# A change to a kernel

A Trainium2 kernel in Tile. Each change is traced through the code before it is run; then its result is given, and at the end why.

## The inputs

From the reference program:

~~~python
D_MODEL = 1024
BATCH = 1
SEQ = 512
DEPTH = 2
D_MIX = 2 * D_MODEL
GROUP_W = D_MIX // 4
CHUNK = 128
Q_BLOCK = 128
ROPE_THETA = 10000.0
EPS = 1e-6
NEG_INF = -1e30
RET_HEADS = 4
RET_DK = 64
RET_DV = GROUP_W // RET_HEADS
DIFF_HEADS = 4
DIFF_DK = 64
DIFF_DV = GROUP_W // DIFF_HEADS
SSD_HEAD_DIM = 64
SSD_HEADS = GROUP_W // SSD_HEAD_DIM
SSD_GROUPS = 2
SSD_STATE = 128
SSD_CONV = 4
SSD_XBC = GROUP_W + 2 * SSD_GROUPS * SSD_STATE
MLSTM_HEADS = 4
MLSTM_DH = GROUP_W // MLSTM_HEADS
MLSTM_CONV = 4
RET_COLS = 2 * RET_HEADS * RET_DK + 2 * GROUP_W
DIFF_COLS = 4 * GROUP_W
SSD_COLS = SSD_XBC + SSD_HEADS + GROUP_W
MLSTM_COLS = 2 * GROUP_W + GROUP_W + GROUP_W + 2 * MLSTM_HEADS + GROUP_W
IN_COLS = RET_COLS + DIFF_COLS + SSD_COLS + MLSTM_COLS
kernel_name = 'hymba_style_retention_diffattn_ssd_mlstm'
_first_inputs = setup_inputs
_narrow_inputs = setup_inputs
~~~

## The kernel

This version passes the check below. Parts that the changes do not touch are left out, as marked.

~~~python
import math
import heapq
from contextlib import ExitStack
import numpy as np
import concourse.bass as bass
import concourse.tile as tile
from concourse import bass_utils, mybir
from concourse._compat import with_exitstack
F32 = mybir.dt.float32
F32R = mybir.dt.float32r
BF16 = mybir.dt.bfloat16
AF = mybir.ActivationFunctionType
ALU = mybir.AluOpType
AX = mybir.AxisListType
P = 128
S = 512
D = 1024
NT = S // P
KD = D // P
DEPTH = 2
GW = 512
EPS = 1e-6
NEG = -1e30
RQ, RV, RZ = 0, 512, 1024
DQ, DK, DV, DZ = 1536, 2048, 2560, 3072
XS, BC, DT, SZ = 3584, 4096, 4608, 4616
MQ, MK, MV, MO, MG, MZ = 5128, 5640, 6152, 6664, 7176, 7184
BLOCKS = [("mv", MV), ("mo", MO), ("mq", MQ), ("mk", MK), ("mz", MZ),
# ... lines 29 to 31 left out
BIDX = {n: i for i, (n, _) in enumerate(BLOCKS)}
GROUPS = {"r": 0, "d": 1, "s": 2, "m": 3}
R_GB, R_AL, R_SD, R_LAM = 0, 16, 24, 32
R_W = 32
V_M, V_S, V_D, V_W = 80, 84, 88, 89
ORDER = ["mv", "gates", "mq", "mk", "mlstm", "mo", "mz", "dk", "dq", "diff", "dv", "dz", "m", "xs", "bc", "ssd", "d",
         "rqk", "sz", "rv", "ret", "rz", "s", "r"]
BIG = {"w", "e", "whi", "wlo", "uh", "ul", "bcm", "raw", "z", "ft", "mh", "ml", "qs"}
END = {"cv", "cvh", "nlam", "aneg"}
QS = 4
W = {'norm': 9.0, 'g1': 1.5, 'g2': 7.3, 'g3': 1.8, 'g4': 12.4, 'mB': 1.8, 'mB3': 3.0, 'mC': 1.3, 'mN': 5.0, 'mF': 9.6, 'sB': 10.2,
# ... lines 43 to 45 left out
C_ID, C_TRI, C_TRIL, C_DEC, C_QW, C_KW, C_CC, C_SS, C_SG, C_CD = (
    0, 128, 256, 384, 896, 1152, 1156, 1668, 2180, 2196)
C_W = 2198
def _consts():
# ... lines 50 to 67 left out
    c[:, C_CC:C_CC + S] = np.tile(cos.T, (4, 1))
    c[:, C_SS:C_SS + S] = np.tile(np.concatenate([-sin.T, sin.T], 0), (2, 1))
# ... lines 70 to 72 left out
class Trunk:
    def __init__(self, ctx, tc, aps, dbg=None):
# ... lines 75 to 77 left out
        mk = lambda n, b, **k: ctx.enter_context(tc.tile_pool(name=n, bufs=b, **k))
        self.cp = mk("cp", 1)
# ... lines 80 to 89 left out
        self.done = set()
    def mm(self, out, lhsT, rhs, start=True, stop=True, share=1.0, **kw):
        n = 1
        for d in rhs.shape[1:]:
            n *= d
        self.clk += max(n, 64 if lhsT.dtype == F32 else 256) / 2400.0 * (4 if lhsT.dtype == F32 else 1) * share
        self.nc.tensor.matmul(out, lhsT=lhsT, rhs=rhs, start=start, stop=stop, **kw)
    def tr(self, out, src, ident=None):
        self.clk += 0.107
        self.nc.tensor.transpose(out, src, self.ident if ident is None else ident)
    def later(self, delay, fn):
        self.n += 1
        heapq.heappush(self.heap, (self.clk + delay, self.n, fn))
    def spawn(self, gen, delay=0.0):
        def step():
            for w in gen:
                self.later(w, step)
                return
        self.later(delay, step)
    def due(self):
        while self.heap and self.heap[0][0] <= self.clk:
            heapq.heappop(self.heap)[2]()
    def drive(self, filler):
        for w in filler:
            self.due()
            if w == "wait":
                assert self.heap
                t, _, fn = heapq.heappop(self.heap)
                self.clk = max(self.clk, t)
                fn()
        while self.heap:
            t, _, fn = heapq.heappop(self.heap)
            self.clk = max(self.clk, t)
            fn()
    def wait(self, key):
        while key not in self.done:
            yield "wait"
    def t(self, tag, shape, dt=F32, bufs=None):
        self.n += 1
        pool = self.pool if tag in BIG else self.end if tag in END else self.small
        return pool.tile(shape, dt, tag=tag, name=f"{tag}_{self.n}", bufs=bufs)
    def pg(self):
        return self.t("w", [P, 512], bufs=9)
    def ev(self):
        return self.t("e", [P, 512], bufs=4)
    def sm(self, shape, dt=F32, tag=None, bufs=8):
        w = int(np.prod(shape[1:]))
        tag = tag or ("s4" if w <= 8 else "s64")
        return self.t(tag, shape, dt, bufs=bufs)
    def psum(self, tag="S"):
        self.n += 1
        _, b = heapq.heappop(self.banks)
        p = self.ps.tile([P, 512], F32, tag=f"b{b}", name=f"ps{tag}_{self.n}", bufs=1)
        self.bank[id(p)] = p, b
        return p
    def free(self, *ps, lag=1.0):
        for p in ps:
            q, b = self.bank.pop(id(p))
            assert q is p
            heapq.heappush(self.banks, (self.clk + lag, b))
    def setup(self):
        nc = self.nc
        self.h = [self.hp.tile([P, D], F32, name=f"h{t}") for t in range(NT)]
        row = self.t("raw", [1, D], bufs=2)
        nc.scalar.dma_start(out=row, in_=self.nrm[0:1, :])
        for half in range(2):
            hs = slice(half * 512, (half + 1) * 512)
            nc.sync.dma_start(out=self.h[0][:, hs], in_=self.x[0:P, hs])
        cst = self.cp.tile([P, C_W], F32, name="cst")
        nc.sync.dma_start(out=cst[:, 0:P], in_=self.cst[:, 0:P])
        self.rest = lambda: nc.sync.dma_start(out=cst[:, P:], in_=self.cst[:, P:])
        self.c = lambda o, w, p=P: cst[:p, o:o + w]
        self.ident = self.c(C_ID, P)
        self.ones = self.cp.tile([P, P], F32, name="ones")
        nc.vector.memset(self.ones, 1.0)
        self.nhalf = self.cp.tile([P, 8], F32, name="nhalf")
        nc.vector.memset(self.nhalf, -0.5)
        self.zrow = self.cp.tile([4, P], F32, name="zrow")
        nc.vector.memset(self.zrow, 0.0)
        p = self.psum()
        def warm(n):
            for _ in range(n):
                self.mm(p[:, 0:P], lhsT=self.ones, rhs=self.ones)
        warm(4)
        self.nw = [self.psum() for _ in range(2)]
        for half in range(2):
            self.mm(self.nw[half], lhsT=self.ones[0:1, :], rhs=row[:, half * 512:(half + 1) * 512])
        warm(3)
        self.free(p)
    def setup2(self):
        nc = self.nc
        self.cap = self.cp.tile([P, P], F32, name="cap")
        nc.vector.tensor_scalar(self.cap, self.c(C_TRI, P), 1.0, -NEG, ALU.subtract, ALU.mult)
        self.mlow = self.c(C_TRIL, P)
    def rsqrt(self, out, m, n):
        self.nc.gpsimd.tensor_tensor(out=out, in0=m, in1=self.nhalf[:, :n], op=ALU.pow)
    def bc(self, ap, n):
        return ap.unsqueeze(2).to_broadcast([ap.shape[0], ap.shape[1], n])
    def norm_stats(self, t, cuts=(0, 512, D)):
        nc = self.nc
        n = len(cuts) - 1
        ms = self.sm([P, n])
        e = EPS * D
        for i in range(n):
            w = cuts[i + 1] - cuts[i]
            junk = self.t("e", [P, 512], BF16, bufs=4)
            nc.scalar.activation(junk[:, 0:w], self.h[t][:, cuts[i]:cuts[i + 1]], AF.Square,
                                 accum_out=ms[:, i:i + 1])
            m = self.sm([P, 1])
            if i < n - 1:
                nc.vector.tensor_scalar(m, ms[:, i:i + 1], e, None, ALU.add)
                e = m
            else:
                nc.vector.tensor_scalar(m, ms[:, i:i + 1], e, 1.0 / D, ALU.add, ALU.mult)
        r = self.sm([P, 1])
        self.rsqrt(r, m, 1)
        return r
    def load_nw(self, l, eng):
        self.nw = [self.t("bcm", [P, 512], bufs=2) for _ in range(2)]
        for half in range(2):
            eng.dma_start(out=self.nw[half],
                          in_=self.nrm[l:l + 1, half * 512:(half + 1) * 512].to_broadcast([P, 512]))
    def params(self, l):
        nc = self.nc
        self.l = l
        if l:
            self.load_nw(l, nc.scalar)
        self.loads(l)
        self.spawn(self.params2(l), 12.0)
    def loads(self, l):
        nc = self.nc
        rows = self.t("rows", [P, R_W], bufs=1)
        nc.sync.dma_start(out=rows, in_=self.rows[l:l + 1, 0:R_W].to_broadcast([P, R_W]))
        lam = self.t("w", [P, 256], bufs=9)
        nc.sync.dma_start(out=lam, in_=self.rows[l:l + 1, R_LAM:R_LAM + 256].to_broadcast([P, 256]))
        cv = self.t("cv", [P, V_W], bufs=2)
        nc.sync.dma_start(out=cv, in_=self.convp[l])
        self.prm = rows, lam, cv
    def params2(self, l):
# ... lines 229 to 231 left out
        nc.vector.tensor_scalar(self.cvh, cv[:, 0:V_M].rearrange("p (a b c) -> p a b c", a=2, b=8), 0.5, None, ALU.mult)
        self.rw = lambda o, w: rows[:, o:o + w]
        lam_init = 0.8 - 0.6 * math.exp(-0.3 * l)
        nc.vector.tensor_scalar(cv[:, V_D:V_W], cv[:, V_D:V_W], 0.5 * (1.0 - lam_init), None, ALU.mult)
# ... lines 236 to 243 left out
        le = self.sm([P, 2])
        nc.scalar.activation(le, ls, AF.Exp)
        self.nlam = self.sm([P, 1], tag="nlam", bufs=2)
        nc.vector.tensor_tensor(out=self.nlam, in0=le[:, 1:2], in1=le[:, 0:1], op=ALU.subtract)
        nc.vector.tensor_scalar(self.nlam, self.nlam, -lam_init, None, ALU.add)
        self.aneg = self.sm([P, 8], tag="aneg", bufs=2)
        nc.scalar.activation(self.aneg, self.rw(R_AL, 8), AF.Exp)
        nc.vector.tensor_scalar(self.aneg, self.aneg, -1.0, None, ALU.mult)
        yield 0
    def norm_in(self):
        self.uh = self.t("uh", [P, KD, S], F32R, bufs=1)
        self.ul = self.t("ul", [P, KD, S], F32R, bufs=1)
    def norm_in_t(self, t):
# ... lines 257 to 261 left out
        for half in range(2):
            u = self.ev()
            hs = slice(half * 512, (half + 1) * 512)
            nc.vector.scalar_tensor_tensor(u, self.h[t][:, hs], r, self.nw[half], ALU.mult, ALU.mult)
            us.append(u)
        yield W["norm"]
        for half in range(2):
# ... lines 269 to 272 left out
    def norm_tr(self, t, half, u):
        nc = self.nc
        p = self.psum()
        for j in range(4):
            self.tr(p[:, j * P:(j + 1) * P], u[:, j * P:(j + 1) * P])
        pv = p.rearrange("p (k t) -> p k t", k=4)
        oh = self.uh[:, half * 4:half * 4 + 4, t * P:(t + 1) * P]
        ol = self.ul[:, half * 4:half * 4 + 4, t * P:(t + 1) * P]
        nc.scalar.copy(out=oh, in_=pv)
        nc.vector.tensor_tensor(out=ol, in0=pv, in1=oh.bitcast(F32), op=ALU.subtract)
        self.free(p)
    def split_half(self, raw, scale):
        nc = self.nc
        hi = self.t("whi", [P, 512], F32R, bufs=10)
        lo = self.t("wlo", [P, 512], F32R, bufs=10)
        with self.tc.high_priority(W["hp"]):
            if scale is None:
                nc.scalar.copy(out=hi, in_=raw)
                nc.vector.tensor_tensor(out=lo, in0=raw, in1=hi.bitcast(F32), op=ALU.subtract)
            else:
                nc.scalar.activation(hi, raw, AF.Copy, scale=scale)
                nc.vector.scalar_tensor_tensor(lo, raw, scale, hi.bitcast(F32), ALU.mult, ALU.subtract)
        return hi, lo
    def split_w(self, src, scales=(None, None)):
        raw = self.t("raw", [P, 2, 512], bufs=2)
        self.nc.sync.dma_start(out=raw, in_=src)
        return [self.split_half(raw[:, j, :], scales[j]) for j in range(2)]
    def load_block(self, name):
        b = BIDX[name]
        return [q for g in range(4) for q in self.split_w(self.win[self.l, b, :, 2 * g:2 * g + 2, :])]
    def start(self, evac):
        nc = self.nc
        E = mybir.EngineType
        b = BIDX["mv"]
        w = [[None, None] for _ in range(KD)]
        us, ms, rs = {}, {}, {}
        def run(g, n=None):
            for i, _ in enumerate(g):
                if n and i == n - 1:
                    return
        def squares(t):
            ms[t] = self.sm([P, 2])
            for half in range(2):
                junk = self.t("e", [P, 512], BF16, bufs=4)
                nc.scalar.activation(junk, self.h[t][:, half * 512:(half + 1) * 512], AF.Square,
                                     accum_out=ms[t][:, half:half + 1])
        def scale(t):
            m = self.sm([P, 1])
            nc.vector.tensor_scalar(m, ms[t][:, 0:1], EPS * D, None, ALU.add)
            m2 = self.sm([P, 1])
            nc.vector.tensor_scalar(m2, ms[t][:, 1:2], m, 1.0 / D, ALU.add, ALU.mult)
            rs[t] = self.sm([P, 1])
            self.rsqrt(rs[t], m2, 1)
        def mul(t):
            us[t] = [self.ev(), self.ev()]
            for half in range(2):
                nc.vector.scalar_tensor_tensor(us[t][half], self.h[t][:, half * 512:(half + 1) * 512], rs[t],
                                               self.nw[half], ALU.mult, ALU.mult)
        def trans(t):
            for half in range(2):
                self.norm_tr(t, half, us[t][half])
            self.done.add(("u", 0, t))
        def hi(k, eng=nc.scalar.copy):
            w[k][0] = self.t("whi", [P, 512], F32R, bufs=10)
            eng(out=w[k][0], in_=raw[k])
        def lo(k, eng=nc.vector):
            w[k][1] = self.t("wlo", [P, 512], F32R, bufs=10)
            eng.tensor_tensor(out=w[k][1], in0=raw[k], in1=w[k][0].bitcast(F32), op=ALU.subtract)
        with self.tc.manual_schedule(engines={E.Activation, E.DVE, E.Pool, E.SP}):
            self.setup()
            load = lambda t: nc.sync.dma_start(out=self.h[t], in_=self.x[t * P:(t + 1) * P, :])
            raw = []
            for k in range(KD):
                raw.append(self.t("z", [P, 512], bufs=8))
                nc.sync.dma_start(out=raw[k], in_=self.win[0, b, :, k, :])
                if k == 1:
                    load(1)
            load(2)
            load(3)
            self.rest()
            self.loads(0)
            orders = ["h0 h1 l0 l1 h2 h3 h4 h6 l2 h5 l4 l3 h7 l6 l5 l7", "h0 h1 h2 h3 l0 l1 l2 l3 h4 h5 h6 h7 l4 l5 l6 l7"]
            pr = [self.proj_tok("mv", evac, w, (t,), [(int(x[1]), ("hl".index(x[0]),)) for x in orders[min(t, 1)].split()])
                  for t in range(NT)]
            squares(0)
            scale(0)
            mul(0)
            hi(0, nc.vector.tensor_copy)
            trans(0)
            lo(0)
            hi(1)
            hi(2)
            hi(3)
            lo(1)
            run(pr[0], 6)
            squares(1)
            hi(4, nc.vector.tensor_copy)
            hi(6, nc.vector.tensor_copy)
            lo(4, nc.gpsimd)
            scale(1)
            lo(2)
            hi(5)
            hi(7)
            mul(1)
            lo(6, nc.gpsimd)
            lo(3)
            run(pr[0], 6)
            trans(1)
            lo(5)
            lo(7, nc.gpsimd)
            run(pr[0], 2)
            squares(2)
            run(pr[1], 4)
            run(pr[0])
            scale(2)
            mul(2)
            run(pr[1], 4)
            squares(3)
            trans(2)
            scale(3)
            mul(3)
            self.free(*self.nw, lag=3.0)
            run(pr[1])
            self.gates_w()
            run(pr[2], 8)
            trans(3)
            run(pr[2])
            run(pr[3])
            self.setup2()
        yield
    def steps_of(self, tiles, staggered):
        h = KD // 2 if staggered else KD
        for i, t in enumerate(tiles):
            if not i:
                yield from ((t, k) for k in range(h))
            for k in range(h, KD):
                yield t, k
                if i + 1 < len(tiles):
                    yield tiles[i + 1], k - h
            if not staggered and i + 1 < len(tiles):
                yield from ((tiles[i + 1], k) for k in range(KD))
    def proj_tok(self, name, evac, w=None, toks=range(NT), order=None):
        w = w or self.load_block(name)
        steps = [(t, k, parts) for t in toks for k, parts in order] if order else \
                [(t, k, (0, 1)) for t, k in self.steps_of(list(toks), name != "mv")]
        banks, n = {}, {}
        for t, k, parts in steps:
            if t not in banks:
                yield from self.wait(("u", self.l, t))
                banks[t] = self.psum("pj")
                n[t] = 0
            p = banks[t]
            ts_ = slice(t * P, (t + 1) * P)
            for part in parts:
                for u in (self.uh,) if part else (self.uh, self.ul):
                    n[t] += 1
                    self.mm(p, lhsT=u[:, k, ts_], rhs=w[k][part], start=(n[t] == 1), stop=(n[t] == 3 * KD))
            yield
            if n[t] == 3 * KD:
                evac(t, p)
                self.free(p, lag=1.5)
                self.done.add((name, self.l, t))
    def proj_feat(self, name, evac):
        w = self.load_block(name)
        banks = {}
        for f, k in self.steps_of(range(4), True):
            p = banks[f] if k else banks.setdefault(f, self.psum("pj"))
            fs = slice(f * P, (f + 1) * P)
            hi, lo = w[k][0][:, fs], w[k][1][:, fs]
            self.mm(p, lhsT=hi, rhs=self.uh[:, k, :], start=(k == 0), stop=False)
            self.mm(p, lhsT=hi, rhs=self.ul[:, k, :], start=False, stop=False)
            self.mm(p, lhsT=lo, rhs=self.uh[:, k, :], start=False, stop=(k == KD - 1))
            yield
            if k == KD - 1:
                evac(f, p)
                self.free(p, lag=3.0)
    def ev_silu(self, dst, tag, bufs):
        nc = self.nc
        def f(t, p):
            th = self.ev()
            nc.scalar.activation(th, p, AF.Tanh, scale=0.5)
            z = self.t(tag, [P, 512], bufs=bufs)
            nc.vector.scalar_tensor_tensor(z, th, 1.0, p, ALU.add, ALU.mult)
            dst.append(z)
        return f
    def ev_tanh(self, dst):
        def f(t, p):
            z = self.t("z", [P, 512], bufs=8)
            self.nc.scalar.activation(z, p, AF.Tanh, scale=0.5)
            dst.append(z)
        return f
    def ev_v(self, dst):
        def f(t, p):
            v = self.t("v", [P, 4, 129], bufs=4)
            vf = v.rearrange("p a b -> p (a b)")[:, 0:512]
            self.nc.scalar.copy(out=vf, in_=p)
            dst.append(vf)
        return f
    def ev_vaug(self, dst):
        def f(t, p):
            v = self.t("v", [P, 4, 129], bufs=4)
            self.nc.gpsimd.memset(v[:, :, 128:129], 1.0)
            self.nc.scalar.copy(out=v[:, :, 0:128], in_=p.rearrange("p (a b) -> p a b", a=4))
            dst.append(v)
        return f
# ... lines 478 to 499 left out
        def f(j, p):
            x = self.ev()
            with self.tc.high_priority(W["hr"]):
                for q in range(4):
                    o = q ^ 1
                    nc.scalar.activation(x[q * 32:q * 32 + 32, :], p[o * 32:o * 32 + 32, :], AF.Copy, scale=scale)
                r = self.t("ft", [P, 512], bufs=11)
                nc.vector.scalar_tensor_tensor(r, p, scale, self.c(C_CC, S), ALU.mult, ALU.mult)
            nc.gpsimd.tensor_tensor(out=x, in0=x, in1=self.c(C_SS, S), op=ALU.mult)
            nc.vector.tensor_tensor(out=r, in0=r, in1=x, op=ALU.add)
            sink(j, r)
        return f
    def tr4(self, srcs):
        p = self.psum()
        for j, s in enumerate(srcs):
            self.tr(p[:, j * P:(j + 1) * P], s)
        return p
    def finish_mix(self, mix):
        nc = self.nc
        p = self.tr4([mix[:, j * P:(j + 1) * P] for j in range(4)])
        mh = self.t("mh", [P, 512], F32R, bufs=4)
        ml = self.t("ml", [P, 512], F32R, bufs=4)
        nc.scalar.copy(out=mh, in_=p)
        nc.vector.tensor_tensor(out=ml, in0=p, in1=mh.bitcast(F32), op=ALU.subtract)
        self.free(p, lag=1.5)
        return mh, ml
    def out_proj(self, g, mixt, tok_outer=False, after=None, cut=False, heads=False):
        nc = self.nc
        gi = GROUPS[g]
        nw = self.nwc[g]
# ... lines 530 to 535 left out
        for t, hf in order:
            if hf == 0 or not tok_outer:
                yield from self.wait((g, l, t))
            m = lambda t, k: [x[:, t * P:(t + 1) * P] for x in mixt[k]] if heads else \
                [x[:, k * P:(k + 1) * P] for x in mixt[t]]
            cuts = self.cuts if cut and t == NT - 1 else (0, 512, D)
            for c0, c1 in zip(cuts, cuts[1:]):
# ... lines 543 to 547 left out
                for k in range(4):
                    hi, lo = w[hf][k]
                    mh, ml = m(t, k)
                    self.mm(p, lhsT=mh, rhs=hi[:, cs], start=(k == 0), stop=False)
                    self.mm(p, lhsT=ml, rhs=hi[:, cs], start=False, stop=False)
                    self.mm(p, lhsT=mh, rhs=lo[:, cs], start=False, stop=(k == 3))
                    yield
                hs = self.h[t][:, c0:c1]
                nc.vector.tensor_tensor(out=hs, in0=p, in1=hs, op=ALU.add)
                self.free(bank)
            if hf == 1:
                self.done.add(("used " + g, l, t))
            if tok_outer and hf == 1:
                self.spawn(after(t))
    def gates_w(self):
        nc = self.nc
        raw = self.t("graw", [P, KD, 16], bufs=1)
        nc.scalar.dma_start(out=raw, in_=self.wg[self.l])
        wg = self.t("gw", [P, KD, 32], F32R, bufs=1)
        nc.scalar.copy(out=wg[:, :, 0:16], in_=raw)
        nc.vector.tensor_tensor(out=wg[:, :, 16:32], in0=raw, in1=wg[:, :, 0:16].bitcast(F32), op=ALU.subtract)
        self.wg_ = wg
    def gates(self):
# ... lines 571 to 575 left out
        for k in range(KD):
            self.mm(p[0:32, :], lhsT=wg[:, k, :], rhs=self.uh[:, k, :], start=(k == 0), stop=False)
            self.mm(p[0:32, :], lhsT=wg[:, k, :], rhs=self.ul[:, k, :], start=False, stop=(k == KD - 1))
            yield 0
        gf = self.t("w", [32, 512], bufs=9)
        nc.scalar.copy(out=gf, in_=p[0:32, :])
        self.free(p)
        yield W["g1"]
        pt = self.psum()
        for t in range(NT):
            self.mm(pt[:, t * 16:(t + 1) * 16], lhsT=gf[:, t * P:(t + 1) * P], rhs=self.c(C_SG, 16, 32),
                             start=True, stop=True)
        s = lambda: self.t("g64", [P, NT, 16], bufs=7)
        x = s()
        nc.vector.tensor_tensor(out=x, in0=pt[:, 0:64].rearrange("p (t j) -> p t j", t=NT),
                                in1=self.rw(R_GB, 16).unsqueeze(1).to_broadcast([P, NT, 16]), op=ALU.add)
        self.free(pt)
        ax = s()
        nc.vector.scalar_tensor_tensor(ax, x, -1.0, x, ALU.mult, ALU.max)
        z = s()
        nc.scalar.activation(z, ax, AF.Exp, scale=-1.0)
        den = s()
        nc.vector.tensor_scalar(den, z, 2.0, None, ALU.add)
        nc.vector.reciprocal(out=den, in_=den)
        th = s()
        nc.vector.tensor_tensor(out=th, in0=z, in1=den, op=ALU.mult)
        t2 = s()
        nc.vector.tensor_tensor(out=t2, in0=th, in1=th, op=ALU.mult)
        po = s()
        nc.vector.tensor_scalar(po, t2, 2.0 / 17, None, ALU.mult)
        for i in range(7, 0, -1):
            nc.vector.scalar_tensor_tensor(po, po, 2.0 / (2 * i + 1), t2, ALU.add, ALU.mult)
        nc.vector.scalar_tensor_tensor(po, po, 2.0, th, ALU.add, ALU.mult)
        dt = self.t("g32", [P, NT, 8], bufs=8)
        nc.vector.scalar_tensor_tensor(dt, x[:, :, 0:8], 0.0, po[:, :, 0:8], ALU.max, ALU.add)
        a = self.t("g48", [P, NT, 12], bufs=3)
        nc.vector.scalar_tensor_tensor(a[:, :, 8:12], x[:, :, 12:16], 0.0, po[:, :, 12:16], ALU.min, ALU.subtract)
        nc.vector.tensor_tensor(out=a[:, :, 0:8], in0=dt, in1=self.aneg.unsqueeze(1).to_broadcast([P, NT, 8]),
                                op=ALU.mult)
        yield W["g2"]
        pc = self.psum()
        af = a.rearrange("p t j -> p (t j)")
        self.mm(pc[:, 0:48], lhsT=self.c(C_TRI, P), rhs=af, start=True, stop=True)
        self.mm(pc[:, 48:96], lhsT=self.ones, rhs=af, start=True, stop=True)
        cs = self.t("g48", [P, NT, 12], bufs=3)
        tot = self.t("g48", [P, NT, 12], bufs=3)
        nc.vector.tensor_copy(out=cs, in_=pc[:, 0:48].rearrange("p (t j) -> p t j", t=NT))
        nc.vector.tensor_copy(out=tot, in_=pc[:, 48:96].rearrange("p (t j) -> p t j", t=NT))
        self.free(pc)
        g32 = lambda: self.t("g32", [P, NT, 8], bufs=8)
        self.dt_ = dt
        self.ea = g32()
        nc.scalar.activation(self.ea, cs[:, :, 0:8], AF.Exp)
        self.cd = g32()
        nc.scalar.activation(self.cd, tot[:, :, 0:8], AF.Exp)
        dd = g32()
        nc.vector.tensor_tensor(out=dd, in0=tot[:, :, 0:8], in1=cs[:, :, 0:8], op=ALU.subtract)
        self.ds = g32()
        nc.scalar.activation(self.ds, dd, AF.Exp)
        self.ncs = g32()
        nc.vector.tensor_scalar(self.ncs, cs[:, :, 0:8], -1.0, None, ALU.mult)
        st = self.t("w", [P, NT, 96], bufs=9)
        nc.gpsimd.memset(st, 0.0)
        nc.vector.tensor_copy(out=st[:, :, 0:8], in_=cs[:, :, 0:8])
        al = self.t("g16", [P, NT, 4], bufs=6)
        nc.vector.tensor_tensor(out=al, in0=x[:, :, 8:12], in1=cs[:, :, 8:12], op=ALU.subtract)
        nc.vector.tensor_copy(out=st[:, :, 32:36], in_=al)
        nc.vector.tensor_copy(out=st[:, :, 64:68], in_=tot[:, :, 8:12])
        yield W["g3"]
        pr = self.psum()
        for t in range(NT):
            self.tr(pr[0:96, t * P:(t + 1) * P], st[:, t, :])
        arow = self.t("w", [8, 512], bufs=9)
        nc.scalar.copy(out=arow, in_=pr[0:8, :])
        self.adr = self.tc.dram_tile([8, 512], F32, name=f"adr{self.l}")
        nc.sync.dma_start(out=self.adr, in_=arow)
        alr = self.t("w", [4, 512], bufs=9)
        nc.scalar.copy(out=alr, in_=pr[32:36, :])
        btr = self.t("btr", [4, NT], bufs=1)
        nc.scalar.copy(out=btr, in_=pr[64:68, :].rearrange("p (t j) -> p t j", t=NT)[:, :, 0])
        self.free(pr)
        mr = self.t("w", [96, 512], bufs=9)
        nc.gpsimd.memset(mr, 0.0)
        mu = self.t("mu", [4, NT + 1], bufs=1)
        nc.vector.memset(mu[:, 0:1], 0.0)
        for t in range(NT):
# ... lines 662 to 664 left out
            nc.vector.tensor_tensor(out=mu[:, t + 1:t + 2], in0=mr[0:4, e:e + 1], in1=btr[:, t:t + 1], op=ALU.add)
            nc.vector.tensor_copy(out=mr[64:68, ts_], in_=mr[0:4, e:e + 1].to_broadcast([4, P]))
        nc.vector.tensor_copy(out=mr[32:36, :].rearrange("p (t j) -> p t j", t=NT), in_=self.bc(mu[:, 0:NT], P))
        grow = self.t("w", [4, 512], bufs=9)
# ... lines 669 to 676 left out
        nc.vector.tensor_copy(out=mt, in_=pm[:, 0:384].rearrange("p (t j) -> p t j", t=NT))
        self.free(pm)
        g16 = lambda: self.t("g16", [P, NT, 4], bufs=6)
        self.al, self.mu = al, mt[:, :, 32:36]
        q = g16()
        nc.vector.tensor_tensor(out=q, in0=cs[:, :, 8:12], in1=mt[:, :, 0:4], op=ALU.add)
        self.em = g16()
        nc.scalar.activation(self.em, q, AF.Exp, scale=-1.0)
        q2 = g16()
        nc.vector.tensor_tensor(out=q2, in0=al, in1=mt[:, :, 64:68], op=ALU.subtract)
        self.ws = g16()
        nc.scalar.activation(self.ws, q2, AF.Exp)
        q3 = g16()
        nc.vector.tensor_tensor(out=q3, in0=mt[:, :, 32:36], in1=mt[:, :, 64:68], op=ALU.subtract)
        self.cdm = q3
        nc.scalar.activation(q3, q3, AF.Exp)
        self.done.add(("gates", self.l))
    def emit(self, l, t, g, mix, dst):
        if g in self.dbg:
            self.nc.sync.dma_start(out=self.dbg[g][l, t * P:(t + 1) * P, :], in_=mix)
        dst.append(self.finish_mix(mix))
        self.done.add((g, l, t))
    def bcast(self, src, n, t, tag, bufs):
        b = self.t(tag, [P, n, P], bufs=bufs)
        self.nc.sync.dma_start(out=b, in_=src[:, t * P:(t + 1) * P].unsqueeze(0).to_broadcast([P, n, P]))
        return b
    def pause(self, key):
        while key not in self.done:
            yield 0.4
    def mlstm(self, v, th, zs, q, k, res):
        nc = self.nc
        l = self.l
        sc = 128 ** -0.5
        st = None
        yield from self.pause(("gates", l))
        for t in range(NT):
            ts_ = slice(t * P, (t + 1) * P)
            gb = self.bcast(self.gdr, 4, t, "bcm", 2)
            if t:
                qw = self.pg()
                for h in range(4):
                    nc.scalar.activation(qw[:, h * P:(h + 1) * P], gb[:, h, :], AF.Exp, bias=self.mu[:, t, h:h + 1])
                for h in range(4):
                    nc.gpsimd.tensor_tensor(out=qw[:, h * P:(h + 1) * P], in0=qw[:, h * P:(h + 1) * P],
                                            in1=q[h][:, ts_], op=ALU.mult)
            w = self.pg()
            for h in range(4):
                nc.vector.scalar_tensor_tensor(w[:, h * P:(h + 1) * P], gb[:, h, :], self.al[:, t, h:h + 1], self.cap,
                                               ALU.add, ALU.min)
            nc.scalar.activation(w, w, AF.Exp)
            s = self.psum("S")
            for h in range(4):
                self.mm(s[:, h * P:(h + 1) * P], lhsT=k[h][:, ts_], rhs=q[h][:, ts_])
            pt = self.pg()
            nc.vector.scalar_tensor_tensor(pt, s, sc, w, ALU.mult, ALU.mult)
            self.free(s, lag=2.0)
            if t < NT - 1:
                kt = self.tr4([k[h][:, ts_] for h in range(4)])
                kw = self.pg()
                nc.vector.scalar_tensor_tensor(kw.rearrange("p (h d) -> p h d", h=4),
                                               kt.rearrange("p (h d) -> p h d", h=4), sc,
                                               self.bc(self.ws[:, t, :], P), ALU.mult, ALU.mult)
                self.free(kt)
            yield W["mB" if t < NT - 1 else "mB3"]
            yield from self.pause(("mo", l, t))
            num = [self.psum("acc"), self.psum("acc")]
            for h in range(4):
                o = num[h // 2][:, (h % 2) * 129:(h % 2) * 129 + 129]
                self.mm(o, lhsT=pt[:, h * P:(h + 1) * P], rhs=v[t][:, h, :], start=True, stop=(t == 0))
                if t:
                    self.mm(o, lhsT=qw[:, h * P:(h + 1) * P], rhs=st[:, h, :], start=False, stop=True)
            if t < NT - 1:
                yield W["mC"]
                cu = [self.psum("S"), self.psum("S")]
                ns = self.t("state", [P, 4, 129], bufs=2)
                co = [cu[h // 2][:, (h % 2) * 129:(h % 2) * 129 + 129] for h in range(4)]
                for h in range(4):
                    self.mm(co[h], lhsT=kw[:, h * P:(h + 1) * P], rhs=v[t][:, h, :])
                for h in range(4):
                    if t == 0:
                        nc.scalar.copy(out=ns[:, h, :], in_=co[h])
                    else:
                        nc.vector.scalar_tensor_tensor(ns[:, h, :], st[:, h, :], self.cdm[:, t, h:h + 1], co[h],
                                                       ALU.mult, ALU.add)
                self.free(*cu)
                st = ns
            nv = [n[:, 0:258].rearrange("p (h e) -> p h e", h=2) for n in num]
# ... lines 764 to 767 left out
            for j in range(2):
                nc.vector.scalar_tensor_tensor(g[:, j * 256:(j + 1) * 256].rearrange("p (h e) -> p h e", h=2),
                                               th[t][:, j * 256:(j + 1) * 256].rearrange("p (h e) -> p h e", h=2),
                                               1.0, nv[j][:, :, 0:128], ALU.add, ALU.mult)
            self.free(*num, lag=2.0)
            r = self.sm([P, 4])
            nc.vector.tensor_tensor(out=r, in0=den, in1=self.em[:, t, :], op=ALU.max)
# ... lines 775 to 788 left out
            for h in range(4):
                hs = slice(h * P, (h + 1) * P)
                nc.vector.tensor_scalar(g[:, hs], g[:, hs], mv[:, h, 0:1], f2[:, h:h + 1], ALU.subtract, ALU.mult)
            self.spawn(self.fin_m(t, g, zs, res, l))
            yield W["mN"]
    def fin_m(self, t, g, zs, res, l):
        yield from self.pause(("mz", l, t))
        mix = self.pg()
        self.nc.gpsimd.tensor_tensor(out=mix, in0=g, in1=zs[t], op=ALU.mult)
        yield W["mF"]
        self.emit(l, t, "m", mix, res)
    def fin_r(self, l, t, mix, res, zs):
        yield from self.pause(("rz", l, t))
        self.nc.gpsimd.tensor_tensor(out=zs[t], in0=mix, in1=zs[t], op=ALU.mult)
        yield from self.pause(("used s", l, t))
        self.emit(l, t, "r", zs[t], res)
    def ssd(self, xs, bm, cm, zs, res):
        nc = self.nc
        l = self.l
        st = None
        b8 = lambda ap: self.bc(ap, 64)
        v8 = lambda ap: ap.rearrange("p (h d) -> p h d", h=8)
        for t in range(NT):
            ts_ = slice(t * P, (t + 1) * P)
            ab = [self.bcast(self.adr[g * 4:g * 4 + 4, :], 4, t, "bcm", 2) for g in range(2)]
            px = self.tr4([xs[j][:, ts_] for j in range(4)])
            xt = self.pg()
            nc.scalar.copy(out=xt, in_=px)
            self.free(px)
            xdt = self.pg()
            nc.gpsimd.tensor_tensor(out=v8(xdt), in0=v8(xt), in1=b8(self.dt_[:, t, :]), op=ALU.mult)
            cb = self.psum("S")
            for g in range(2):
                self.mm(cb[:, g * P:(g + 1) * P], lhsT=bm[g][:, ts_], rhs=cm[g][:, ts_])
            es = []
            for g in range(2):
                e = self.pg()
                for j in range(4):
                    h = g * 4 + j
                    nc.vector.scalar_tensor_tensor(e[:, j * P:(j + 1) * P], ab[g][:, j, :], self.ncs[:, t, h:h + 1],
                                                   self.cap, ALU.add, ALU.min)
                nc.scalar.activation(e, e, AF.Exp)
                ev = e.rearrange("p (h l) -> p h l", h=4)
                nc.vector.tensor_tensor(out=ev, in0=ev,
                                        in1=cb[:, g * P:(g + 1) * P].unsqueeze(1).to_broadcast([P, 4, P]),
                                        op=ALU.mult)
                es.append(e)
            self.free(cb, lag=3.0)
            if t < NT - 1:
                pb = self.tr4([bm[g][:, ts_] for g in range(2)])
                bt = self.t("bt", [P, 256], bufs=2)
                nc.scalar.copy(out=bt, in_=pb[:, 0:256])
                self.free(pb)
                xds = self.pg()
                nc.gpsimd.tensor_tensor(out=v8(xds), in0=v8(xdt), in1=b8(self.ds[:, t, :]), op=ALU.mult)
            yd = self.pg()
            nc.gpsimd.tensor_tensor(out=v8(yd), in0=v8(xt), in1=b8(self.rw(R_SD, 8)), op=ALU.mult)
            yield W["sB"]
            y = self.psum("acc")
            for h in range(8):
                self.mm(y[:, h * 64:(h + 1) * 64], lhsT=es[h // 4][:, (h % 4) * P:(h % 4 + 1) * P],
                        rhs=xdt[:, h * 64:(h + 1) * 64])
            if t:
                yo = self.psum("acc")
                for g in range(2):
                    self.mm(yo[:, g * 256:(g + 1) * 256], lhsT=cm[g][:, ts_], rhs=st[:, g * 256:(g + 1) * 256])
                y2 = self.pg()
                nc.vector.tensor_tensor(out=v8(y2), in0=v8(yo), in1=b8(self.ea[:, t, :]), op=ALU.mult)
                self.free(yo)
                nc.gpsimd.tensor_tensor(out=yd, in0=yd, in1=y2, op=ALU.add)
            if t < NT - 1:
                cu = self.psum("S")
                for g in range(2):
                    self.mm(cu[:, g * 256:(g + 1) * 256], lhsT=bt[:, g * P:(g + 1) * P],
                            rhs=xds[:, g * 256:(g + 1) * 256])
                ns_ = self.t("state", [P, 4, 129], bufs=2)
# ... lines 865 to 867 left out
                else:
                    nc.gpsimd.tensor_tensor(out=v8(ns), in0=v8(st), in1=b8(self.cd[:, t, :]), op=ALU.mult)
                    nc.vector.tensor_tensor(out=ns, in0=cu, in1=ns, op=ALU.add)
                self.free(cu)
                st = ns
            nc.vector.tensor_tensor(out=yd, in0=y, in1=yd, op=ALU.add)
            self.free(y)
            self.spawn(self.fin_s(t, yd, zs, res, l))
            yield W["sN"]
# ... lines 877 to 892 left out
    def retention(self, qk, v, zs, res):
        nc = self.nc
        l = self.l
        st = None
        v4 = lambda ap: ap.rearrange("p (h d) -> p h d", h=4)
        hr = lambda h: slice((h % 2) * 64, (h % 2) * 64 + 64)
        hc = lambda h: slice((h // 2) * P, (h // 2 + 1) * P)
        for t in range(NT):
            ts_ = slice(t * P, (t + 1) * P)
            if t:
                qw = self.t("cbs", [P, 256], bufs=1)
                for j in range(2):
                    nc.gpsimd.tensor_tensor(out=qw[:, j * P:(j + 1) * P], in0=qk[j][:, ts_],
                                            in1=self.c(C_QW + j * P, P), op=ALU.mult)
            s = [self.psum("S"), self.psum("S")]
            for h in range(4):
                self.mm(s[h % 2][:, hc(h)], lhsT=qk[2 + h // 2][hr(h), ts_], rhs=qk[h // 2][hr(h), ts_])
            sd = self.pg()
            for j in range(2):
                nc.vector.tensor_tensor(out=sd[:, j * 256:(j + 1) * 256], in0=s[j][:, 0:256],
                                        in1=self.c(C_DEC + j * 256, 256), op=ALU.mult)
            self.free(*s)
            if t < NT - 1:
                kw = self.t("bt", [P, 256], bufs=2)
# ... lines 917 to 966 left out
    def split(self, x, tag, bufs):
        nc = self.nc
        hi, lo = [self.t(tag, [P, 512], dt, bufs=bufs).bitcast(F32R) for dt in [F32R if tag == "qs" else F32] * 2]
        nc.scalar.copy(out=hi, in_=x)
        nc.vector.tensor_tensor(out=lo, in0=x, in1=hi.bitcast(F32), op=ALU.subtract)
        return hi, lo
    def split_k(self, dst):
        return lambda h, x: dst.append(self.split(x, "ft", 11))
# ... lines 975 to 1051 left out
        self.free(o, lag=6.0)
# ... lines 1053 to 1061 left out
    def filler(self, depth):
        for l in range(depth):
            if l == 0:
                self.l = 0
                self.norm_in()
            steps = self.layer(l, l == depth - 1)
            for name in ORDER:
                yield from steps[name]()
    def layer(self, l, last):
# ... lines 1071 to 1076 left out
        def begin():
            if l:
                yield from self.proj_tok("mv", self.ev_vaug(mv))
            else:
                yield from self.start(self.ev_vaug(mv))
                self.spawn(self.params2(0))
        def mixer(gen, delay=0.0):
            def f():
                self.spawn(gen(), delay)
                return ()
            return f
        def got_q(h, x):
            dq.append(x)
            self.done.add(("dq", l, h))
        def after(t):
            if last:
                return self.final_t(t)
            if first[0]:
                first[0] = False
                self.params(l + 1)
                self.norm_in()
            return self.norm_in_t(t)
        def end():
            if last:
                self.load_nw(DEPTH, nc.scalar)
            yield from self.out_proj("r", rr, True, after, last)
        tok = lambda name, evac: lambda: self.proj_tok(name, evac)
        feat = lambda name, evac: lambda: self.proj_feat(name, evac)
        return {
# ... lines 1106 to 1108 left out
            "mk": feat("mk", self.ev_conv(mk, 1, 4)),
            "mlstm": mixer(lambda: self.mlstm(mv, th, mz, mq, mk, rm), W["m0"]),
            "mo": tok("mo", self.ev_tanh(th)),
            "mz": tok("mz", self.ev_silu(mz, "z", 8)),
            "m": lambda: self.out_proj("m", rm),
            "dk": feat("dk", self.ev_rope(self.split_k(dk))),
            "dv": tok("dv", self.ev_v(dv)),
            "diff": mixer(lambda: self.diff(dq, dk, dv, dz, rd), W["dS"]),
            "dq": feat("dq", self.ev_rope(got_q, 0.125)),
            "dz": tok("dz", self.ev_silu(dz, "z", 8)),
            "d": lambda: self.out_proj("d", rd, heads=True),
            "xs": feat("xs", self.ev_conv(xs, 0, 0)),
            "bc": feat("bc", self.ev_conv(bc, 0, 4, 3)),
            "ssd": mixer(lambda: self.ssd(xs, bc[0:2], bc[2:4], sz, rs), W["s0"]),
            "sz": tok("sz", self.ev_silu(sz, "z", 8)),
            "s": lambda: self.out_proj("s", rs),
            "rqk": feat("rqk", self.ev_rope(lambda j, x: qk.append(x))),
            "rv": tok("rv", self.ev_v(rv)),
            "ret": mixer(lambda: self.retention(qk, rv, rz, rr)),
            "rz": tok("rz", self.ev_silu(rz, "z", 8)),
            "r": end,
        }
    cuts = (0, 512, 768, D)
    def final_t(self, t):
        nc = self.nc
        if t < NT - 1:
            r = self.norm_stats(t)
            for half in range(2):
                u = self.t("z", [P, 512], bufs=8)
                hs = slice(half * 512, (half + 1) * 512)
                nc.vector.scalar_tensor_tensor(u, self.h[t][:, hs], r, self.nw[half], ALU.mult, ALU.mult)
                nc.sync.dma_start(out=self.out[0, t * P:(t + 1) * P, hs], in_=u)
        else:
            u = [self.t("z", [P, 512], bufs=8) for _ in range(2)]
            for i, (c0, c1) in enumerate(zip(self.cuts, self.cuts[1:])):
                (nc.vector if i else nc.gpsimd).tensor_tensor(out=u[c0 // 512][:, c0 % 512:c0 % 512 + c1 - c0],
                                                              in0=self.h[t][:, c0:c1],
                                                              in1=self.nw[c0 // 512][:, c0 % 512:c0 % 512 + c1 - c0],
                                                              op=ALU.mult)
            r = self.norm_stats(t, self.cuts)
# ... lines 1149 to 1155 left out
def trunk_kernel(ctx: ExitStack, tc, aps, dbg=None, depth=DEPTH):
    k = Trunk(ctx, tc, aps, dbg)
    with tc.manual_schedule(engines={mybir.EngineType.PE}):
        k.drive(k.filler(depth))
def _layout(i):
# ... lines 1161 to 1165 left out
    wo = i["w_out"].reshape(DEPTH, 4, 4, P, 2, 512)
    wo = np.ascontiguousarray(wo.transpose(0, 1, 4, 3, 2, 5))
    nrm = np.concatenate([i["norm_w"], i["final_norm_w"][None]], 0)
    rows = np.concatenate([i["ssd_dt_bias"], i["mlstm_gate_b"], i["ssd_a_log"], i["ssd_d"],
                           i["diff_lambda"].reshape(DEPTH, -1)], 1)
    cv = [np.concatenate([i[n + "_w"], i[n + "_b"][:, None]], 1).reshape(DEPTH, 5, 8, P)
          for n in ("ssd_conv", "mlstm_conv")]
    cv = np.stack(cv, 1).transpose(0, 4, 1, 3, 2).reshape(DEPTH, P, -1)
    cols = [i[n].reshape(DEPTH, -1, P).transpose(0, 2, 1) for n in ("mlstm_norm_w", "ssd_norm_w", "diff_norm_w")]
    cv = np.ascontiguousarray(np.concatenate([cv] + cols, 2))
    return {"x": np.ascontiguousarray(i["x"][0]), "w_in": wb, "w_gate": wg, "w_out": wo,
            "norms": np.ascontiguousarray(nrm), "rows": np.ascontiguousarray(rows), "conv": cv, "consts": _consts()}
_OUTS = [((1, S, D), "float32")]
def kernel(**inputs):
    import concourse.bacc as _bacc
    from concourse.bass_utils import run_bass_kernel_spmd as _run
    nc = _bacc.Bacc("TRN2", target_bir_lowering=False, num_devices=1, dynamic_dma_scratch_size=1024)
    arrays, args = {}, []
    for name, a in _layout({k: np.asarray(v) for k, v in inputs.items()}).items():
        arrays[f"in_{name}_dram"] = a
        args.append(nc.dram_tensor(f"in_{name}_dram", a.shape, mybir.dt.from_np(a.dtype), kind="ExternalInput").ap())
    for i, (shape, dtype) in enumerate(_OUTS):
        args.append(nc.dram_tensor(f"out_{i}_dram", shape, mybir.dt.from_np(np.dtype(dtype)),
                                   kind="ExternalOutput").ap())
    with tile.TileContext(nc) as tc:
        trunk_kernel(tc, args)
    r = _run(nc, [arrays], core_ids=[0])
    return r.results[0]["out_0_dram"]
~~~

## The check

Each version is built for the chip and then run in the instruction-level simulator with its race detector on. The run must end, and the outputs must be finite and agree with the reference within bounds. A version can fail by a data race, a semaphore race, a deadlock, NaN or inf, wrong values, a read of memory that it has not written, or a refusal by the build. The simulator fills memory that was never written with NaN and refuses most reads of bytes that still belong to an earlier tile. Tile gives a tile its slot at its first write; tiles of one tag take their slots in the order in which the code first writes them, while other ready work may be reordered; a deadlock over slots is found when the kernel is built. The race detector takes semaphore waits and drains, with what follows from them, as order. Queue order serves between TensorE's matmuls and transposes, except in the row-tile case below; on another engine it does not order a compute instruction's write after an earlier compute instruction's read, whatever the distance. It also counts as data races, when nothing orders them, two engines on one PSUM bank and 32-partition quadrant, reads included; two matmuls from different row tiles of one tiling mode into one bank and quadrant; and two Pool instructions in which different Q7 cores both read or both write the same 16 partitions, the cores being counted from each operand's start partition. A wait on an engine's compute instruction covers its earlier compute instructions. Most reads of SBUF or PSUM bytes last written under another tensor's name are refused, padding included.

## Change 1, to the kernel above

~~~diff
--- before.py
+++ after.py
@@ -160,7 +160,7 @@
         self.rest = lambda: nc.sync.dma_start(out=cst[:, P:], in_=self.cst[:, P:])
         self.c = lambda o, w, p=P: cst[:p, o:o + w]
         self.ident = self.c(C_ID, P)
-        self.ones = self.cp.tile([P, P], F32, name="ones")
+        self.ones = self.cp.tile([P, 256], F32, name="ones")
         nc.vector.memset(self.ones, 1.0)
         self.nhalf = self.cp.tile([P, 8], F32, name="nhalf")
         nc.vector.memset(self.nhalf, -0.5)
@@ -169,17 +169,15 @@
         p = self.psum()
         def warm(n):
             for _ in range(n):
-                self.mm(p[:, 0:P], lhsT=self.ones, rhs=self.ones)
-        warm(4)
+                self.mm(p[:, 0:256], lhsT=self.ones[:, 0:P], rhs=self.ones)
+        warm(2)
         self.nw = [self.psum() for _ in range(2)]
         for half in range(2):
-            self.mm(self.nw[half], lhsT=self.ones[0:1, :], rhs=row[:, half * 512:(half + 1) * 512])
-        warm(3)
+            self.mm(self.nw[half], lhsT=self.ones[0:1, 0:P], rhs=row[:, half * 512:(half + 1) * 512])
         self.free(p)
     def setup2(self):
         nc = self.nc
-        self.cap = self.cp.tile([P, P], F32, name="cap")
-        nc.vector.tensor_scalar(self.cap, self.c(C_TRI, P), 1.0, -NEG, ALU.subtract, ALU.mult)
+        self.tri = lambda n: self.c(C_TRI, P).unsqueeze(1).to_broadcast([P, n, P])
         self.mlow = self.c(C_TRIL, P)
     def rsqrt(self, out, m, n):
         self.nc.gpsimd.tensor_tensor(out=out, in0=m, in1=self.nhalf[:, :n], op=ALU.pow)
@@ -351,7 +349,7 @@
             load(3)
             self.rest()
             self.loads(0)
-            orders = ["h0 h1 l0 l1 h2 h3 h4 h6 l2 h5 l4 l3 h7 l6 l5 l7", "h0 h1 h2 h3 l0 l1 l2 l3 h4 h5 h6 h7 l4 l5 l6 l7"]
+            orders = ["h0 h1 l0 l1 h2 h3 h4 h6 l2 h5 h7 l4 l6 l3 l5 l7", "h0 h1 h2 h3 h4 h5 h6 h7 l0 l1 l2 l3 l4 l5 l6 l7"]
             pr = [self.proj_tok("mv", evac, w, (t,), [(int(x[1]), ("hl".index(x[0]),)) for x in orders[min(t, 1)].split()])
                   for t in range(NT)]
             squares(0)
@@ -368,19 +366,20 @@
             squares(1)
             hi(4, nc.vector.tensor_copy)
             hi(6, nc.vector.tensor_copy)
-            lo(4, nc.gpsimd)
             scale(1)
             lo(2)
             hi(5)
             hi(7)
             mul(1)
+            run(pr[0], 5)
+            trans(1)
+            lo(4, nc.gpsimd)
             lo(6, nc.gpsimd)
             lo(3)
-            run(pr[0], 6)
-            trans(1)
+            run(pr[1], 4)
             lo(5)
-            lo(7, nc.gpsimd)
-            run(pr[0], 2)
+            lo(7)
+            run(pr[0], 3)
             squares(2)
             run(pr[1], 4)
             run(pr[0])
@@ -616,7 +615,7 @@
         pc = self.psum()
         af = a.rearrange("p t j -> p (t j)")
         self.mm(pc[:, 0:48], lhsT=self.c(C_TRI, P), rhs=af, start=True, stop=True)
-        self.mm(pc[:, 48:96], lhsT=self.ones, rhs=af, start=True, stop=True)
+        self.mm(pc[:, 48:96], lhsT=self.ones[:, 0:P], rhs=af, start=True, stop=True)
         cs = self.t("g48", [P, NT, 12], bufs=3)
         tot = self.t("g48", [P, NT, 12], bufs=3)
         nc.vector.tensor_copy(out=cs, in_=pc[:, 0:48].rearrange("p (t j) -> p t j", t=NT))
@@ -721,15 +720,15 @@
                                             in1=q[h][:, ts_], op=ALU.mult)
             w = self.pg()
             for h in range(4):
-                nc.vector.scalar_tensor_tensor(w[:, h * P:(h + 1) * P], gb[:, h, :], self.al[:, t, h:h + 1], self.cap,
-                                               ALU.add, ALU.min)
-            nc.scalar.activation(w, w, AF.Exp)
+                nc.scalar.activation(w[:, h * P:(h + 1) * P], gb[:, h, :], AF.Exp, bias=self.al[:, t, h:h + 1])
             s = self.psum("S")
             for h in range(4):
                 self.mm(s[:, h * P:(h + 1) * P], lhsT=k[h][:, ts_], rhs=q[h][:, ts_])
             pt = self.pg()
-            nc.vector.scalar_tensor_tensor(pt, s, sc, w, ALU.mult, ALU.mult)
+            nc.vector.scalar_tensor_tensor(pt.rearrange("p (h l) -> p h l", h=4), s.rearrange("p (h l) -> p h l", h=4),
+                                           sc, self.tri(4), ALU.mult, ALU.mult)
             self.free(s, lag=2.0)
+            nc.vector.scalar_tensor_tensor(pt, w, 1.0, pt, ALU.min, ALU.mult)
             if t < NT - 1:
                 kt = self.tr4([k[h][:, ts_] for h in range(4)])
                 kw = self.pg()
@@ -820,20 +819,20 @@
             cb = self.psum("S")
             for g in range(2):
                 self.mm(cb[:, g * P:(g + 1) * P], lhsT=bm[g][:, ts_], rhs=cm[g][:, ts_])
+            cbm = self.t("cbs", [P, 256], bufs=1)
+            nc.vector.tensor_tensor(out=cbm.rearrange("p (g l) -> p g l", g=2),
+                                    in0=cb[:, 0:256].rearrange("p (g l) -> p g l", g=2), in1=self.tri(2), op=ALU.mult)
+            self.free(cb)
             es = []
             for g in range(2):
                 e = self.pg()
                 for j in range(4):
                     h = g * 4 + j
-                    nc.vector.scalar_tensor_tensor(e[:, j * P:(j + 1) * P], ab[g][:, j, :], self.ncs[:, t, h:h + 1],
-                                                   self.cap, ALU.add, ALU.min)
-                nc.scalar.activation(e, e, AF.Exp)
+                    nc.scalar.activation(e[:, j * P:(j + 1) * P], ab[g][:, j, :], AF.Exp, bias=self.ncs[:, t, h:h + 1])
                 ev = e.rearrange("p (h l) -> p h l", h=4)
-                nc.vector.tensor_tensor(out=ev, in0=ev,
-                                        in1=cb[:, g * P:(g + 1) * P].unsqueeze(1).to_broadcast([P, 4, P]),
-                                        op=ALU.mult)
+                nc.vector.scalar_tensor_tensor(ev, ev, 1.0, cbm[:, g * P:(g + 1) * P].unsqueeze(1).to_broadcast([P, 4, P]),
+                                               ALU.min, ALU.mult)
                 es.append(e)
-            self.free(cb, lag=3.0)
             if t < NT - 1:
                 pb = self.tr4([bm[g][:, ts_] for g in range(2)])
                 bt = self.t("bt", [P, 256], bufs=2)
~~~

### Trace

1. The hunks, in order.
- `setup`: `ones` grows from [128,128] to [128,256] fp32. Warm-up matmuls write `p[:, 0:256]`, two instead of four, and `warm(3)` goes. The `nw` broadcast uses `ones[0:1, 0:P]`.
- `setup2`: tile `cap` and its vector op go. `self.tri(n)` is a broadcast view of `cst[:, 128:256]`.
- `start`: both `orders` strings change. Calls to `lo`, `run`, `trans(1)` move, touching tags "whi", "wlo" and the PSUM banks of `pr[0]`, `pr[1]`.
- `gates`: `lhsT=self.ones[:, 0:P]`.
- `mlstm`: the clamp before Exp goes. Exp runs per head with `bias=self.al[...]`. `pt` is masked by `tri(4)`, then multiplied by `min(w, 1)`.
- `ssd`: new tile `cbm`, tag "cbs", bufs=1. `cb` is freed early. Exp runs per head with `bias=self.ncs[...]`, followed by `min(e,1) * cbm`.

2. The wider `ones`. `memset(self.ones, 1.0)` covers all 256 columns. The warm-up output is 256 fp32, 1 KiB, inside one bank. lhsT [128,128] with rhs [128,256] is legal. The three printed matmuls that take `ones` as lhsT now slice `0:P`. `diff`, `fin_s`, `retention` and others are partly left out, so further uses of `self.ones` or `self.cap` cannot be seen. SBUF: `ones` adds 512 B per partition and `cap` returns 512 B, net zero.

3. Does any `run` read a `w[k][part]` still `None`? Each `run` step is one entry of the order. For `pr[0]` the order is h0 h1 l0 l1 h2 h3 | h4 h6 l2 h5 h7 | l4 l6 l3 | l5 l7.
- `run(pr[0], 6)` needs h0..h3, l0, l1, all traced before it.
- `run(pr[0], 5)` needs h4, h6, l2, h5, h7: `hi(4)`, `hi(6)`, `lo(2)`, `hi(5)`, `hi(7)` precede it.
- `trans(1)` adds `("u",0,1)`, so `self.wait` in `run(pr[1], 4)` yields nothing, and h0..h3 exist.
- `run(pr[0], 3)` needs l4, l6, l3, all written.
- `run(pr[1], 4)` covers h4..h7. `run(pr[0])` covers l5, l7 after `lo(5)`, `lo(7)`, then evacuates.
- The next `run(pr[1], 4)` covers l0..l3 and `run(pr[1])` ends it.
Each order holds 8 h entries of two matmuls and 8 l entries of one: 24 = `3 * KD`. `start` and `stop` land on the first and last.

4. Slots and banks in `start`. "whi" and "wlo" hold 8 tiles each out of 10. With both `nw` banks, `pr[0]` and `pr[1]` live, four banks are held, plus a transpose bank taken and freed per `norm_tr`. The bank heap is set up in left-out lines; the chip has 8. The ScalarE, DVE, Pool and SP order follows the trace, and every producer is traced before its reader, so no cycle forms here through data alone.

5. Tag "cbs". `cbm` is [128,256], the same shape as `qw` in `retention`, bufs=1. `cbm` is written by one DVE op and read by the two `scalar_tensor_tensor` ops before the next `yield`. `qw` is written at the top of a retention trip with t≥1, and its readers are in left-out lines. If an ssd trip were traced between the write of `qw` and its PE readers, `cbm` would wait for those matmuls. ORDER puts "d", "rqk", "sz", "rv" between "ssd" and "ret", so overlap is doubtful, and the weights in `W` are partly hidden. This stays a possibility only.

6. Operand legality. The `cbm` op has one PSUM input (`cb`) and one SBUF input, both from partition 0. The `pt` op has `s` in PSUM and `tri(4)` in SBUF. `C_TRI` is loaded by `self.rest()` before `setup2`. The activation takes a [128,1] bias pointer, as the `qw` activation does with `self.mu`. `cb` is now read by DVE alone, and `s` likewise. The in-place DVE ops on `pt` and `ev` follow their writers on the same tile, which Tile tracks. Nothing here is refused.

7. What did `cap` do? `cap = (tri - 1) * 1e30`: 0 where tri is 1, -1e30 where tri is 0. `tri` as lhsT forms the cumulative sum `cs`, so tri[s,l] = 1 for s ≤ l. The old code took `min(arg, cap)` before Exp. The argument was therefore at most 0 on kept entries and -1e30 on masked ones, and Exp never saw a positive value. The new code feeds the raw argument to Exp on all 128×128 entries.

8. The size of the argument in `ssd`. `ab[g][:, j, :]` is the row `cs[l, h]` broadcast over partitions (`st[:, :, 0:8]` transposed into `arow`, then `adr`). `ncs = -cs[s, h]`. So arg[s,l] = cs[l] - cs[s], with `a = dt * aneg`, `aneg = -exp(a_log)` and `dt` = softplus > 0. `cs` falls strictly along the chunk.
- s ≤ l: arg ≤ 0, finite.
- s > l: arg = sum of dt·A over l+1..s, positive. The largest is s=127, l=0, a sum of 127 terms.
fp32 exp overflows above about 88.7. That needs a mean dt·A above 88.7/127 ≈ 0.70 in one of 8 heads, 4 chunks and 2 layers. The input values are not printed. With a zero-centred gate, softplus is about 0.7 or more, and A ≥ 1 already reaches the limit. With the usual state-space setup (A from 1 to 16, dt bias giving 0.001 to 0.1, plus projection noise that raises the mean), A=12 and dt=0.06 give 91. The clamp before Exp fits arguments that are large. Overflow to +inf in `e` is likely.

9. The same in `mlstm`. arg[s,l] = `gb[l] + al[s]`, with `al = i - cs_f`. The lines that form `grow` are left out; `qw = exp(gb + mu)` suggests the negated running maximum. For s > l the argument is then about the summed |log-sigmoid| of the forget gate plus the input-gate spread. Log-sigmoid near -0.7 gives about 89 over 127 steps. A forget bias of +3 gives about 6. Overflow here hangs on `mlstm_gate_b` and is only possible.

10. Does inf reach the output? In `ssd`, `scalar_tensor_tensor(ev, ev, 1.0, cbm, ALU.min, ALU.mult)` computes min(inf, 1) = 1, times `cbm` = cb·0 = 0. In `mlstm`, `min(w, 1.0) * pt` meets a zero `pt` on masked entries. No inf·0 occurs, so the outputs stay finite. Kept entries give min(exp(arg), 1) = exp(min(arg, 0)), the old value. The arithmetic is equivalent. The inf still sits in `e` as the output of the activation, between ScalarE and DVE. The Trainium skill, page "ScalarE activation tables: per-element evaluation and per-set limits", states that inputs above a threshold take a saturation cubic; the Trainium skill does not say what Exp returns there. The check lists NaN or inf as a failure, on the way as well as in an output.

11. Weighing. The scheduling, shape and slot changes close in steps 2 to 6, apart from the possible "cbs" contention, which would show at build. Final values match by step 10. The live fault is the unclamped `nc.scalar.activation(e[...], ab[g][:, j, :], AF.Exp, bias=self.ncs[...])`, which on every schedule writes +inf above the diagonal once a chunk's decay exceeds 88.7; the `mlstm` Exp comes earlier and may do the same. If the decays stay small, the `ALU.min` line lets the version pass. The forecast is an inf on the way.

Verdict before the run: it produces NaN or inf (chance of passing: 33 in 100).

### Result

The version produced NaN or inf.

~~~text
NonfiniteError: dt.float32@bcm_1061_3417_set+256:[[512, 128], [1, 128]]_acted has 464 nonfinite elements, 2.83203125%
~~~

## Trying a fix

Steps 8 to 10 found this fault. The 464 nonfinite elements, 2.83203125% of a 128 by 128 block, belong to an Exp reading head 2 (`+256`) of a `bcm` tile, in `mlstm` or `ssd`. Both need their bound before Exp; masking by `self.tri` can stay.

~~~diff
--- before.py
+++ after.py
@@ -721,5 +721,7 @@
             w = self.pg()
             for h in range(4):
-                nc.scalar.activation(w[:, h * P:(h + 1) * P], gb[:, h, :], AF.Exp, bias=self.al[:, t, h:h + 1])
+                nc.vector.tensor_scalar(w[:, h * P:(h + 1) * P], gb[:, h, :], self.al[:, t, h:h + 1], 0.0,
+                                        ALU.add, ALU.min)
+            nc.scalar.activation(w, w, AF.Exp)
             s = self.psum("S")
             for h in range(4):
@@ -829,5 +831,7 @@
                 for j in range(4):
                     h = g * 4 + j
-                    nc.scalar.activation(e[:, j * P:(j + 1) * P], ab[g][:, j, :], AF.Exp, bias=self.ncs[:, t, h:h + 1])
+                    nc.vector.tensor_scalar(e[:, j * P:(j + 1) * P], ab[g][:, j, :], self.ncs[:, t, h:h + 1], 0.0,
+                                            ALU.add, ALU.min)
+                nc.scalar.activation(e, e, AF.Exp)
                 ev = e.rearrange("p (h l) -> p h l", h=4)
                 nc.vector.scalar_tensor_tensor(ev, ev, 1.0, cbm[:, g * P:(g + 1) * P].unsqueeze(1).to_broadcast([P, 4, P]),
~~~

Every argument of the two Exps is now at most 0, so each result lies between 0 and about 1, and the triangular mask zeroes the unwanted half as before. Kept entries have the original values. No tile, tag or PSUM bank is added, and TensorE order is unchanged. The remaining risk is a second fault later in the run; that is small. Chance of passing: 90 in 100.

The patched version passed the check.

The run confirms that bounding the argument before `AF.Exp` removes the nonfinite result; the patched version was not run on a chip. The patch cures the fault and adds no order beyond the data flow. It gives up adding the bias inside the per-head ScalarE Exp, so VectorE has the add and bound again. The try puts the bound in both mixers and no run tested either alone, so which Exp overflowed is not proven. The block at `+256` is head 2 in `mlstm`, but in `ssd` it is head 2 or head 6, by `h = g * 4 + j`. The later `ALU.min` by 1.0 is now spare.

## Why change 1 failed

The rule comes from the message: a nonfinite activation result stops the run, even where a later operation masks it. Before the change, `ALU.add, ALU.min` against `self.cap` came ahead of `AF.Exp` in both mixers, so no argument of these Exps was above 0.

By the code, min(inf, 1) times a masked zero is 0, so likely only the checker objects. This is not run on a chip. The Trainium skill, page "ScalarE activation tables: per-element evaluation and per-set limits", gives inputs at or above a function's high threshold a saturation cubic.

The trace in hindsight. Steps 7, 8 and 10 decided it: the clamp moved behind the Exp, the masked arguments can be positive, and a nonfinite intermediate fails the check. Step 11 has a slip: the masked entries s > l lie below the diagonal of `e`, whose partitions are s and whose columns are l, not above it; the forecast does not rest on this.

Step 8 rested on guessed input sizes, step 9 on the left-out lines forming `grow`, and steps 2, 4 and 5 on left-out users of `ones` and `cap`, the bank heap and the readers of `qw`.

The results settle that an argument does overflow and that "cbs" gave no deadlock at build. The patched version keeps the reordered `start`, the wider `ones`, the `tri` mask and `cbm`, and passes, so the forecast was right to leave those out of the fault.

To carry over. When a change moves a causal mask or clamp from before an `AF.Exp` to after it, bound the argument on the masked entries over the whole chunk against about 88.7. A later `min` that repairs the value does not stop the simulator from refusing the nonfinite activation result.
